# A change to a kernel

A Trainium2 kernel in Tile for eight cores. Each change is traced through the code before it is run; then its result is given, and at the end why.

## The inputs

From the reference program:

~~~python
D_MODEL = 1024
BATCH = 1
SEQ = 512
DEPTH = 2
CHUNK = 64
N_META = 16
N_A_LAYERS = DEPTH // 2
N_B_LAYERS = DEPTH - N_A_LAYERS
S5_GROUP = 16
S5_GROUPS = D_MODEL // S5_GROUP
S5_STATE = 64
S5_MIN_STEP = 1e-3
S5_MAX_STEP = 1e-1
N_HEADS = 16
N_KV_HEADS = 4
HEAD_DIM = 64
GQ = N_HEADS // N_KV_HEADS
WINDOW = 128
WINDOW_CHUNKS = WINDOW // CHUNK
FFN_DIM = 2816
CONV_WIDTH = 3
RMS_EPS = 1e-6
NEG_INF = -1e30
kernel_name = 'yoco_s5_swa_sink_convffn_meta'
_drawn_inputs = setup_float32
def setup_float32(seed: int = 0) -> dict:
    key = jax.random.key(0)
    ks = jax.random.split(key, 24)
    nrm = jax.random.normal
    f32 = jnp.float32
    D, F, G, P, Hc = D_MODEL, FFN_DIM, S5_GROUPS, S5_STATE, S5_GROUP
    qd, kvd = N_HEADS * HEAD_DIM, 2 * N_KV_HEADS * HEAD_DIM
    n_idx = jnp.arange(P, dtype=f32)
    return {
        'x': nrm(ks[0], (BATCH, SEQ, D), f32),
        'meta': nrm(ks[1], (N_META, D), f32),
        's5_norm': 1.0 + 0.02 * nrm(ks[2], (N_A_LAYERS, D), f32),
        's5_lambda_re': -0.5 + 0.01 * nrm(ks[3], (N_A_LAYERS, G, P), f32),
        's5_lambda_im': math.pi * n_idx + 0.01 * nrm(ks[4], (N_A_LAYERS, G, P), f32),
        's5_log_step': jax.random.uniform(ks[5], (N_A_LAYERS, G), f32, math.log(S5_MIN_STEP), math.log(S5_MAX_STEP)),
        's5_b_re': nrm(ks[6], (N_A_LAYERS, G, P, Hc), f32) * (2 * Hc) ** -0.5,
        's5_b_im': nrm(ks[7], (N_A_LAYERS, G, P, Hc), f32) * (2 * Hc) ** -0.5,
        's5_c_re': nrm(ks[8], (N_A_LAYERS, G, Hc, P), f32) * (2 * P) ** -0.5,
        's5_c_im': nrm(ks[9], (N_A_LAYERS, G, Hc, P), f32) * (2 * P) ** -0.5,
        's5_d': nrm(ks[10], (N_A_LAYERS, D), f32),
        's5_w_glu': nrm(ks[11], (N_A_LAYERS, D, 2 * D), f32) * D ** -0.5,
        'kv_norm': 1.0 + 0.02 * nrm(ks[12], (D,), f32),
        'w_kv': nrm(ks[13], (D, kvd), f32) * D ** -0.5,
        'attn_norm': 1.0 + 0.02 * nrm(ks[14], (N_B_LAYERS, D), f32),
        'w_q': nrm(ks[15], (N_B_LAYERS, D, qd), f32) * D ** -0.5,
        'sinks': 0.5 * nrm(ks[16], (N_B_LAYERS, N_HEADS), f32),
        'w_o': nrm(ks[17], (N_B_LAYERS, qd, D), f32) * qd ** -0.5,
        'ffn_norm': 1.0 + 0.02 * nrm(ks[18], (DEPTH, D), f32),
        'ffn_w_up': nrm(ks[19], (DEPTH, D, 2 * F), f32) * D ** -0.5,
        'ffn_conv': nrm(ks[20], (DEPTH, CONV_WIDTH, 2 * F), f32) * CONV_WIDTH ** -0.5,
        'ffn_w_down': nrm(ks[21], (DEPTH, F, D), f32) * F ** -0.5,
        'final_norm': 1.0 + 0.02 * nrm(ks[22], (D,), f32),
    }
def setup_float32(seed=0):
    import zlib
    import numpy as np
    out = dict(_drawn_inputs(seed))
    spreads = {}
    factors = {'s5_norm': 5.671,
     's5_lambda_re': 8.0,
     's5_b_re': 2.898,
     's5_b_im': 2.92,
     's5_c_re': 2.888,
     's5_c_im': 2.876,
     'kv_norm': 8.0,
     'attn_norm': 8.0,
     'sinks': 4.288,
     'ffn_norm': 2.784,
     'final_norm': 2.825}
    for name, (base, spread) in spreads.items():
        noise = np.random.default_rng([zlib.crc32(name.encode()), seed]).standard_normal(out[name].shape)
        drawn = base * np.exp(spread * noise) if base else spread * noise
        out[name] = __import__('jax').numpy.asarray(drawn.astype(out[name].dtype))
    for name, factor in factors.items():
        out[name] = (out[name] * factor).astype(out[name].dtype)
    return out
def setup_inputs():
    return {k: jnp.asarray(v).astype(jnp.bfloat16) for k, v in setup_float32(0).items()}
~~~

## The kernel

This version passes the check below. Parts that the changes do not touch are left out, as marked.

~~~python
import math
import concourse.bass as bass
from concourse import mybir
BF = mybir.dt.bfloat16
HF = mybir.dt.float16
F32 = mybir.dt.float32
I32 = mybir.dt.int32
AF = mybir.ActivationFunctionType
ALU = mybir.AluOpType
AX = mybir.AxisListType
CORES = ("core_a", "core_b", "hbm")
GROUPS = [list(range(8))]
STARTS = [0, 144, 272, 400]
SIZES = [144, 128, 128, 128]
NQ = len(SIZES)
FT = [(0, 128), (128, 128), (256, 96)]
# ... lines 17 to 37 left out
class Kernel:
    def __init__(self, tc, ins, outs, pool, ps_up, ps_blk, ps_ms):
        self.tc, self.nc, self.ins = tc, tc.nc, ins
# ... lines 41 to 45 left out
        self.between = []
    def sb(self, shape, dtype, name):
        self.count += 1
        return self.pool.tile(shape, dtype, name=f"{name}_{self.count}")
# ... lines 50 to 54 left out
    def sc(self, shape, dtype, tag):
        self.count += 1
        return self.pools["sc"].tile(shape, dtype, tag=tag, name=f"{tag}_{self.count}")
    def ps(self, kind, dtype=F32):
        self.count += 1
        return self.pools[kind].tile(
            [128, 512 if dtype == F32 else 1024], dtype, tag=kind, name=f"ps_{kind}_{self.count}"
        )
    def send(self, dst, src, **pattern):
        sem = self.cc.sems[self.sent]
        self.sent += 1
        inc = self.cc.remote_dma_broadcast_einops(dst, src, remote_sem=sem, **pattern)
        self.cc.wait_inc(sem, inc, acquire=[dst])
    def gather(self, dst, src):
        self.send(dst, src, repeat="R p f -> S p R f")
    def alltoall(self, dst, src):
        self.send(dst, src, rearrange="R p S f -> S p R f")
    def constants(self):
# ... lines 73 to 76 left out
        g_.affine_select(
            out=self.identf[:], in_=self.identf[:], compare_op=ALU.not_equal, fill=1.0,
            base=0, pattern=[[-1, 128]], channel_multiplier=1,
        )
        self.ident = self.sb([128, 128], HF, "ident")
# ... lines 82 to 103 left out
    def load_small(self):
        nc, ins = self.nc, self.ins
        self.pid = nc.sync.partition_id()
# ... lines 107 to 112 left out
        nc.scalar.dma_start(out=self.ls[:], in_=ins["s5_log_step"].rearrange("o g -> g o"))
        nc.scalar.dma_start(out=self.lam[:, 0, :], in_=ins["s5_lambda_re"][0])
        self.b1 = self.sb([128, 8, 16], BF, "b1")
        self.b2 = self.sb([128, 8, 16], BF, "b2")
        bre = ins["s5_b_re"][0].rearrange("g p h -> p g h")
        bim = ins["s5_b_im"][0].rearrange("g p h -> p g h")
# ... lines 119 to 121 left out
        nc.sync.dma_start(out=self.gbc[:], in_=ins["s5_norm"].broadcast_to([128, 128]))
# ... lines 123 to 125 left out
        nc.sync.dma_start(out=self.cn[:, 0, :], in_=ins["s5_c_re"][0].rearrange("g h p -> (g h) p"))
        nc.sync.dma_start(out=self.cn[:, 1, :], in_=ins["s5_c_im"][0].rearrange("g h p -> (g h) p"))
        self.dbc = self.sb([16, 128], BF, "dbc")
        nc.sync.dma_start(out=self.dbc[:], in_=ins["s5_d"].broadcast_to([16, 128]))
        self.gr = self.sb([40, 128], BF, "gr")
        row = lambda ap: ap.rearrange("o (b p) -> (o b) p", p=128)
        nc.sync.dma_start(out=self.gr[0:8], in_=row(ins["attn_norm"]))
        nc.sync.dma_start(out=self.gr[8:16], in_=ins["kv_norm"].rearrange("(b p) -> b p", p=128))
        nc.sync.dma_start(out=self.gr[16:32], in_=row(ins["ffn_norm"]))
        nc.sync.dma_start(out=self.gr[32:40], in_=ins["final_norm"].rearrange("(b p) -> b p", p=128))
        self.skb = self.sb([128, 1], BF, "skb")
        nc.sync.dma_start(out=self.skb[0:64], in_=ins["sinks"][:, 0:1].broadcast_to([64, 1]))
        nc.sync.dma_start(out=self.skb[64:128], in_=ins["sinks"][:, 1:2].broadcast_to([64, 1]))
        self.cvr = self.sb([6, 2, 352], BF, "cvr")
        cv = ins["ffn_conv"].rearrange("l t f -> (l t) f")
        for v in range(2):
            nc.sync.dma_start(out=self.cvr[:, v, :], in_=cv[:, bass.ds(self.pid * 352 + v * 2816, 352)])
    def after(self, dma, ins):
        if ins is not None:
            self.tc.add_manual_dep(
                dma.ins, ins.ins.name,
                mybir.DependencyInfo(mybir.DependencyClass.Sync, mybir.DependencyReason.DATA), reason="load later",
            )
    def weight_tiles(self):
        self.wg = self.sb([128, 8, 2, 128], BF, "wg")
        self.wkv = self.sb([128, 8, 2, 64], BF, "wkv")
        self.wq = self.sb([128, 8, 128], BF, "wq")
# ... lines 153 to 165 stand in the diff
        for v in range(2):
            self.after(nc.sync.dma_start(out=self.wg[:, :, v, :], in_=glu[:, :, bass.ds(pid * 128 + v * 1024, 128)]), gate)
        wkv = ins["w_kv"].rearrange("(k p) n -> p k n", p=128)
        for v in range(2):
            self.after(nc.sync.dma_start(
# ... lines 171 to 177 stand in the diff
        t = lambda n, dt=F32: self.sb([parts, free], dt, name + n)
        x, h, y, w, u, y1, w1, u1 = t("x"), t("h", I32), t("y"), t("w"), t("u"), t("y1"), t("w1"), t("u1")
        v.tensor_scalar(x[:], ss, 1.0 / 1024.0, EPS, op0=ALU.mult, op1=ALU.add)
        yield
        v.tensor_single_scalar(h[:], x[:].bitcast(I32), 1, op=ALU.logical_shift_right)
        yield
        v.tensor_scalar(y[:].bitcast(I32), h[:], -1, 0x5F3759DF, op0=ALU.mult, op1=ALU.add)
        yield
        v.tensor_mul(w[:], x[:], y[:])
        yield
        v.tensor_mul(u[:], w[:], y[:])
        yield
        v.scalar_tensor_tensor(y1[:], u[:], -3.0, y[:], op0=ALU.add, op1=ALU.mult)
        yield
        v.scalar_tensor_tensor(w1[:], u[:], -3.0, w[:], op0=ALU.add, op1=ALU.mult)
        yield
        v.tensor_mul(u1[:], w1[:], y1[:])
        yield
        yield from out(u1, y1)
    def tick(self, n=1):
        while n and self.between:
            if next(self.between[0], self) is self:
                self.between.pop(0)
            else:
                n -= 1
    def drain(self):
        while self.between:
            self.tick()
    def mainbufs(self):
        self.ht = self.sb([128, 66, 8], BF, "ht")
        self.allp = self.sb([128, 8, 8], F32, "s5allp")
        self.bufs = {
            tag: [self.sb([128, size * SIZES[q] // 128], HF, f"{tag}{q}") for q in range(NQ)]
            for tag, size in (("ha", 1024), ("rc", 1024), ("r1", 128), ("part", 1024))
        }
        self.bufs["og"] = [self.sb([128, 8, 256 if SIZES[q] > 128 else 128], BF, f"og{q}") for q in range(NQ)]
        self.gt = [self.sb([128, SIZES[q]], HF, f"gt{q}") for q in range(NQ)]
    def s5(self):
# ... lines 216 to 227 left out
        tp = self.ps("ms", BF)
        for i in (2, 0, 1):
            pe.transpose(tp[:, i * 8:(i + 1) * 8], rows[:, i].rearrange("g d p -> g (d p)"), self.identb[0:8, 0:8])
        dt, lre, lim, xr, th = small("dt"), small("lre"), small("lim"), small("xr"), small("th")
# ... lines 232 to 252 left out
        mx, tt, rn, fr, mag = t3("mx", 16), t3("tt", 16), t3("rn", 16), t3("fr", 16), t3("mag", 16)
# ... lines 254 to 277 left out
        tcc = self.ps("ms", BF)
# ... lines 279 to 306 left out
        gate = v.reduce_sum(tot[:], self.allp[:].rearrange("p r j -> p j r"), axis=AX.X)
# ... lines 308 to 314 left out
        tick = self.tick
# ... lines 316 to 335 left out
        self.drain()
# ... lines 337 to 348 left out
        tm = self.ps("ms", HF)
# ... lines 350 to 352 left out
        tu = self.ps("ms", HF)
# ... lines 354 to 388 left out
            pb, pw = self.ps("up"), self.ps("up")
# ... lines 390 to 394 left out
        for hf in range(2):
            pk = self.ps("blk")
# ... lines 397 to 405 left out
        tx = self.ps("ms", BF)
# ... lines 407 to 426 left out
            py = self.ps("blk")
# ... lines 428 to 437 left out
        tg = self.ps("ms", HF)
# ... lines 439 to 442 left out
        for q in range(NQ):
            c0, nc_ = STARTS[q] // 8, SIZES[q] // 8
# ... lines 445 to 451 left out
    def layer_params(self):
        nc = self.nc
        keep, self.pool = self.pool, self.main
        tg = self.ps("ms", BF)
        nc.tensor.transpose(tg[:, 0:40], self.gr[:], self.identb[0:40, 0:40])
        self.gain = self.sb([128, 40], F32, "gain")
        nc.vector.tensor_scalar(self.gain[:], tg[:, 0:40], 0.0625, None, op0=ALU.mult)
        tcv = self.ps("ms", BF)
        for m, (f0, fn) in enumerate(FT):
            for v in range(2):
                i = (m * 2 + v) * 6
                nc.tensor.transpose(tcv[0:fn, i:i + 6], self.cvr[:, v, f0:f0 + fn], self.identb[0:6, 0:6])
# ... lines 464 to 466 left out
        for m, (f0, fn) in enumerate(FT):
            nc.vector.tensor_copy(self.cw[0:fn, m, 0, :], tv[0:fn, m, 0, :])
            nc.vector.tensor_scalar(self.cw[0:fn, m, 1, :], tv[0:fn, m, 1, :], 0.5, None, op0=ALU.mult)
        self.grep = []
        for i in (16, 24, 32):
            t = self.sb([128, 8, 18], F32, "grep")
            nc.gpsimd.tensor_copy(t[:], self.gain[:, i:i + 8].unsqueeze(2).broadcast_to([128, 8, 18]))
            self.grep.append(t)
# ... lines 475 to 477 left out
        self.diagonals(0)
        self.pool = keep
    def diagonals(self, l):
        self.nc.gpsimd.tensor_mul(
            self.diag[l][:], self.ident[:].unsqueeze(1).unsqueeze(1).broadcast_to([128, 3, 3, 128]),
            self.cw[:, :, 0, 3 * l:3 * l + 3].unsqueeze(3).broadcast_to([128, 3, 3, 128]))
    def qkv_params(self):
        nc = self.nc
        keep, self.pool = self.pool, self.main
        self.wq16 = self.sb([128, 8, 128], HF, "wq16")
        self.wkv16 = self.sb([128, 8, 2, 64], HF, "wkv16")
        wide = lambda i: self.gain[:, i:i + 8].unsqueeze(2).broadcast_to([128, 8, 128])
        nc.gpsimd.tensor_mul(self.wkv16[:].rearrange("p k v d -> p k (v d)"), self.wkv[:].rearrange("p k v d -> p k (v d)"), wide(8))
        nc.gpsimd.tensor_mul(self.wq16[:], self.wq[:], wide(0))
        self.pool = keep
# ... lines 493 to 500 stand in the diff
                nc.gpsimd.memset(tab[64 * hd:64 * hd + 64, r:r + 1], -(2.0 ** (-(2 * r + hd + 1) / 2)))
# ... lines 502 to 515 stand in the diff
        nc.vector.tensor_max(dist[:, 0:64], dist[:, 0:64], dist[:, 128:192])
# ... lines 517 to 528 stand in the diff
        self.weven = [self.sb([128, 64], HF, f"weven{q}") for q in range(NQ)]
        self.wodd = [self.sb([128, 64], HF, f"wodd{q}") for q in range(NQ)]
        self.vm = self.sb([16, 64], HF, "vm")
        self.qz, self.fo = [], []
        for q in range(NQ):
            ng = 3 if q == 0 else 2
            qz = self.sb([128, ng, 128], HF, f"qz{q}")
            nc.gpsimd.memset(qz[0:64, :, 64:128], 0.0)
            nc.gpsimd.memset(qz[64:128, :, 0:64], 0.0)
            self.qz.append(qz)
            fo = self.sb([128, 256 if SIZES[q] > 128 else 128], BF, f"fo{q}")
            if SIZES[q] > 128:
                nc.gpsimd.memset(fo[64:128], 0.0)
            self.fo.append(fo)
        self.pool = keep
    def glu(self, q):
        nc = self.nc
        N, n = SIZES[q], SIZES[q] // 8
        pu = self.ps("up")
        for v in range(2):
            for k in range(8):
                nc.tensor.matmul(pu[:, v * 256:v * 256 + N], self.wg[:, k, v, :], self.ga[q][:, k, :], start=(k == 0), stop=(k == 7))
# ... lines 551 to 557 stand in the diff
            h1[:].rearrange("p s t -> p (s t)"), hv[:], 0.5,
            self.ht[:, c0:c0 + N // 8, :].rearrange("p c j -> p (c j)"), op0=ALU.mult, op1=ALU.add)
        r1 = self.exbuf("r1", q, [8, n])
        self.alltoall(r1, h1[:])
        return r1
    def stats(self, q, sq):
        n = SIZES[q] // 8
        pss = self.ps("ms")
        for b in range(8):
            self.nc.tensor.matmul(pss[:, 0:n], self.ones[:], sq[:, b, :], start=(b == 0), stop=(b == 7))
        return pss[:, 0:n]
    def normed(self, q, sq, hg, name, hn):
        v = self.nc.vector
        n = SIZES[q] // 8
        wide = lambda t: t[:].unsqueeze(1).broadcast_to([128, 8, n])
        hy = self.sb([128, 8, n], F32, name + "hy")
        def finish(t, y):
            v.tensor_mul(hy[:], hg, wide(y))
            yield
            v.scalar_tensor_tensor(hn, wide(t), -12.0, hy[:], op0=ALU.add, op1=ALU.mult)
            yield
        return self.rsqrt_steps(self.stats(q, sq), 128, n, name + "rs", finish)
    def norm(self, q, h, grep, name):
        nc = self.nc
        n = SIZES[q] // 8
        sq = self.sb([128, 8, n], HF, name + "sq")
        nc.scalar.activation(sq[:], h, AF.Square)
        if grep is not None:
            hg = self.sb([128, 8, n], F32, name + "hg")
            nc.vector.tensor_mul(hg[:], h, grep[:, :, 0:n])
            h = hg[:]
        yield
        hn = self.sb([128, 8, n], HF, name + "hn")
        yield from self.normed(q, sq, h, name, hn[:])
        ha = self.exbuf("ha", q, [8, 8, n])
        self.gather(ha.rearrange("p r b t -> p r (b t)"), hn[:].rearrange("p b t -> p (b t)"))
        self.st[q] = ha
    def scatter(self, q, mms):
        nc = self.nc
        N, n = SIZES[q], SIZES[q] // 8
        part = self.exbuf("part", q, [8, 8, n])
        for bi, (b0, nb) in enumerate(((0, 3), (3, 3), (6, 2))):
            pb = self.ps("blk")
            for b in range(nb):
                for i, (lhsT, rhs) in enumerate(mms):
                    nc.tensor.matmul(pb[:, b * 144:b * 144 + N], lhsT(b0 + b), rhs, start=(i == 0), stop=(i == len(mms) - 1))
            src = pb[:, 0:432].rearrange("p (b c) -> p b c", c=144)[:, 0:nb, 0:N].rearrange("p b (s t) -> p b s t", s=8)
# ... lines 605 to 610 stand in the diff
        self.alltoall(rc.rearrange("p r b t -> p r (b t)"), part.rearrange("p r b t -> p r (b t)"))
        return rc
    def reduce(self, q, rc, h, name):
        nc = self.nc
        n = SIZES[q] // 8
        ph = self.ps("ms")
        for r in range(8):
            nc.tensor.matmul(ph[:, 0:8 * n], self.ident[:], rc[:, r].rearrange("p b t -> p (b t)"), start=(r == 0), stop=(r == 7))
        hs = self.sb([128, 8, n], F32, name + "h")
        nc.vector.tensor_add(hs[:], ph[:, 0:8 * n].rearrange("p (b t) -> p b t", b=8), h)
        return hs[:]
    def ffn_up(self, q, l, m):
        nc = self.nc
        ha = self.st[q]
        N, t0 = SIZES[q], STARTS[q]
        f0, fn = FT[m]
        pu = self.ps("up")
        pv = pu[0:fn, 0:512].rearrange("p (v c) -> p v c", v=2)
        for g in range(2):
            for k in range(8):
                nc.tensor.matmul(
                    pv[:, g, 0:N].rearrange("p (s t) -> p s t", s=8),
                    self.wu[l][:, k, g, f0:f0 + fn], ha[:, :, k, :], start=(k == 0), stop=(k == 7),
                )
        nc.scalar.copy(self.ups[0:fn, m, :, 2 + t0:2 + t0 + N], pv[:, :, 0:N])
        a2 = self.sc([128, 144], F32, "cva")[:, 0:N]
        nc.scalar.mul(a2[0:fn], pv[:, 1, 0:N], self.cw[0:fn, m, 1, 3 * l + 2:3 * l + 3])
        return a2
    def ffn_conv(self, q, l, m, a2, act):
        nc = self.nc
        v = nc.vector
        N, t0 = SIZES[q], STARTS[q]
        f0, fn = FT[m]
        tap = lambda t: self.cw[0:fn, m, 1, 3 * l + t:3 * l + t + 1]
        x = lambda t: self.ups[0:fn, m, 1, t0 + t:t0 + t + N]
        pc = self.ps("blk")
        for t in range(3):
            nc.tensor.matmul(pc[0:fn, 0:N], self.diag[l][0:fn, m, t, 0:fn], self.ups[0:fn, m, 0, t0 + t:t0 + t + N],
                             start=(t == 0), stop=(t == 2))
        th = self.sc([128, 144], F32, "cvth")[:, 0:N]
        nc.scalar.activation(th[0:fn], pc[0:fn, 0:N], AF.Tanh, scale=0.5)
        a1 = self.sc([128, 144], F32, "cvb")[:, 0:N]
        v.scalar_tensor_tensor(a1[0:fn], x(1), tap(1), a2[0:fn], op0=ALU.mult, op1=ALU.add)
        self.tick()
        a0 = self.sc([128, 144], HF, "cvc")[:, 0:N]
        v.scalar_tensor_tensor(a0[0:fn], x(0), tap(0), a1[0:fn], op0=ALU.mult, op1=ALU.add)
        self.tick()
# ... lines 658 to 695 stand in the diff
        if q == 0:
            nc.tensor.transpose(pv[0:16, 64:128], self.vk[64:128, 0:16], self.ident[64:128, 64:128])
            v.tensor_copy(self.vm[:], pv[0:16, 64:128])
        v.tensor_copy(self.wodd[q][:], pv[:, 0:64])
# ... lines 700 to 769 stand in the diff
                nc.tensor.matmul(o, self.vm[:], ptm[:, gi, 64 * hd:64 * hd + on], start=True, stop=(kw == 0), skip_group_check=True)
                if kw:
# ... lines 772 to 777 stand in the diff
    def final(self, q, h):
        nc = self.nc
        n = SIZES[q] // 8
        nm = f"fin{q}"
        sq = self.sb([128, 8, n], HF, nm + "sq")
        nc.scalar.activation(sq[:], h, AF.Square)
        hg = self.sb([128, 8, n], F32, nm + "hg")
        nc.vector.tensor_mul(hg[:], h, self.grep[2][:, :, 0:n])
        yield
        hn = self.sb([128, n, 8], HF, nm + "hn")
        yield from self.normed(q, sq, hg[:], nm, hn[:].rearrange("p t b -> p b t"))
        halves = 2 if n * 8 > 128 else 1
        rows = n * 8 // halves
        pt = self.ps("ms", HF)
        for i in range(halves):
            nc.tensor.transpose(pt[0:rows, i * 128:(i + 1) * 128], hn[:].rearrange("p t b -> p (t b)")[:, i * rows:(i + 1) * rows], self.ident[:])
        ot = self.fo[q]
        nc.vector.tensor_copy(ot[0:rows], pt[0:rows, 0:halves * 128])
        og = self.bufs["og"][q]
        self.gather(og[:], ot[:])
        out = self.out[0]
        base = STARTS[q] - 16
        if halves == 1:
            dst = out[base:base + 8 * n].rearrange("t d -> (t d)").rearrange("(r m c) -> m r c", r=8, c=128)
            nc.sync.dma_start(out=dst, in_=og[:])
        else:
            hn2 = n // 2
            for i in range(2):
                b = base + n + hn2 * i
                dst = out[b:b + 7 * n].rearrange("t d -> (t d)").rearrange("(r m c) -> m r c", r=7, c=128)
                nc.sync.dma_start(out=dst[0:rows], in_=og[0:rows, 1:8, i * 128:(i + 1) * 128])
            k = n - 16
            nc.sync.dma_start(out=out[0:k].rearrange("t d -> (t d)").rearrange("(m c) -> m c", c=128),
                              in_=og[(hn2 - k) * 8:hn2 * 8, 0, 128:256])
# ... lines 812 to 816 left out
    def run(self):
# ... lines 818 to 822 left out
        shared = [self.allp[:]] + [t[:] for tag in ("ha", "rc", "r1", "og") for t in self.bufs[tag]]
        with tc.collective(replica_groups=GROUPS, shared_outs=shared, sems=1 + 9 * NQ) as cc:
            self.cc = cc
            self.body()
    def body(self):
        tc = self.tc
        self.main = self.pool
        with tc.sbuf_pool(name="s5", bufs=1) as p5:
            self.pool = p5
            self.s5()
# ... lines 833 to 925 stand in the diff
        tc.psum_pool(name="pup", bufs=2) as ps_up,
        tc.psum_pool(name="pblk", bufs=3) as ps_blk,
        tc.psum_pool(name="pms", bufs=3) as ps_ms,
    ):
        Kernel(tc, ins, outs, pool, ps_up, ps_blk, ps_ms).build()
~~~

## The check

Each version is built for the chip and then run in the instruction-level simulator with its race detector on. The run must end, and the outputs must be finite and agree with the reference within bounds. A version can fail by a data race, a semaphore race, a deadlock, NaN or inf, wrong values, a read of memory that it has not written, or a refusal by the build. The simulator fills memory that was never written with NaN and refuses most reads of bytes that still belong to an earlier tile. Tile gives a tile its slot at its first write; tiles of one tag take their slots in the order in which the code first writes them, while other ready work may be reordered; a deadlock over slots is found when the kernel is built.

## Change 1, to the kernel above

~~~diff
--- before.py
+++ after.py
@@ -153,13 +153,15 @@
         self.wo = self.sb([128, 1024], BF, "wo")
         self.wu = [self.sb([128, 8, 2, 352], BF, "wu") for l in range(2)]
         self.wd = [self.sb([128, 3, 1024], BF, "wd") for l in range(2)]
-    def load_ffn(self, l, gate):
+    def load_ffn_part(self, l, i, gate):
         nc, ins, pid = self.nc, self.ins, self.pid
-        up = ins["ffn_w_up"][l].rearrange("(k p) n -> p k n", p=128)
-        for v in range(2):
-            self.after(nc.sync.dma_start(out=self.wu[l][:, :, v, :], in_=up[:, :, bass.ds(pid * 352 + v * 2816, 352)]), gate)
-        self.after(nc.sync.dma_start(out=self.wd[l][:, 0:2, :], in_=ins["ffn_w_down"][l, 0:256].rearrange("(k p) n -> p k n", p=128)), gate)
-        self.after(nc.sync.dma_start(out=self.wd[l][0:96, 2, :], in_=ins["ffn_w_down"][l, 256:352]), gate)
+        if i < 2:
+            up = ins["ffn_w_up"][l].rearrange("(k p) n -> p k n", p=128)
+            self.after(nc.sync.dma_start(out=self.wu[l][:, :, i, :], in_=up[:, :, bass.ds(pid * 352 + i * 2816, 352)]), gate)
+        elif i == 2:
+            self.after(nc.sync.dma_start(out=self.wd[l][:, 0:2, :], in_=ins["ffn_w_down"][l, 0:256].rearrange("(k p) n -> p k n", p=128)), gate)
+        elif i == 3:
+            self.after(nc.sync.dma_start(out=self.wd[l][0:96, 2, :], in_=ins["ffn_w_down"][l, 256:352]), gate)
     def load_weights(self, gate):
         nc, ins, pid = self.nc, self.ins, self.pid
         glu = ins["s5_w_glu"][0].rearrange("(k p) n -> p k n", p=128)
@@ -171,7 +173,8 @@
                 out=self.wkv[:, :, v, :], in_=wkv[:, :, bass.ds((pid // 2) * 64 + v * 256, 64)]
             ), gate)
         self.after(nc.sync.dma_start(out=self.wq[:], in_=ins["w_q"][0].rearrange("(k p) n -> p k n", p=128)), gate)
-        self.load_ffn(0, gate)
+        for i in range(4):
+            self.load_ffn_part(0, i, gate)
         self.after(nc.sync.dma_start(out=self.wo[:], in_=ins["w_o"][0]), gate)
     def rsqrt_steps(self, ss, parts, free, name, out):
         v = self.nc.vector
@@ -493,8 +496,6 @@
     def attn_params(self):
         nc = self.nc
         keep, self.pool = self.pool, self.main
-        self.sink = self.sb([128, 1], F32, "sink")
-        nc.gpsimd.tensor_copy(self.sink[:], self.skb[:])
         tab = self.sb([128, 8], F32, "slopetab")
         for r in range(8):
             for hd in range(2):
@@ -502,14 +503,15 @@
         slope = self.sb([128, 1], F32, "slope")
         nc.sync.dma_start(out=slope[:], in_=tab[:, bass.ds(self.pid, 1)])
         di = self.sb([128, 64], I32, "di")
-        mi = self.sb([128, 9, 16], I32, "mi")
+        mi = self.sb([128, 9, 17], I32, "mi")
+        nc.gpsimd.memset(mi[:, :, 16:17], 0)
         for hd in range(2):
             h = slice(64 * hd, 64 * hd + 64)
             nc.gpsimd.iota(di[h], pattern=[[-1, 64]], base=0, channel_multiplier=1)
-            nc.gpsimd.iota(mi[h, 0:8, :], pattern=[[64, 8], [-1, 16]], base=16, channel_multiplier=1)
-            nc.gpsimd.iota(mi[h, 8, :], pattern=[[-1, 16]], base=0, channel_multiplier=1)
-        dist = self.sb([128, 192 + 144], F32, "dist")
-        dm = dist[:, 192:336].rearrange("p (c k) -> p c k", c=9)
+            nc.gpsimd.iota(mi[h, 0:8, 0:16], pattern=[[64, 8], [-1, 16]], base=16, channel_multiplier=1)
+            nc.gpsimd.iota(mi[h, 8, 0:16], pattern=[[-1, 16]], base=0, channel_multiplier=1)
+        dist = self.sb([128, 192 + 153], F32, "dist")
+        dm = dist[:, 192:345].rearrange("p (c k) -> p c k", c=9)
         nc.gpsimd.tensor_copy(dist[:, 0:64], di[:])
         nc.gpsimd.tensor_scalar(dist[:, 64:128], dist[:, 0:64], 64.0, None, op0=ALU.add)
         nc.gpsimd.tensor_scalar(dist[:, 128:192], dist[:, 0:64], -1.0, None, op0=ALU.mult)
@@ -517,12 +519,13 @@
         nc.gpsimd.tensor_copy(dist[:, 128:192], dist[:, 0:64])
         nc.gpsimd.tensor_copy(dm, mi[:])
         ng = self.sb([128, 16], F32, "ng")
-        nc.gpsimd.tensor_scalar(ng[:], dm[:, 8, :], -1.0, None, op0=ALU.mult)
-        nc.vector.tensor_max(dm[:, 8, :], dm[:, 8, :], ng[:])
+        nc.gpsimd.tensor_scalar(ng[:], dm[:, 8, 0:16], -1.0, None, op0=ALU.mult)
+        nc.vector.tensor_max(dm[:, 8, 0:16], dm[:, 8, 0:16], ng[:])
         nc.gpsimd.tensor_scalar(dist[:], dist[:], slope[:], None, op0=ALU.mult)
-        self.bhi = self.sb([128, 336], HF, "bhi")
+        nc.gpsimd.tensor_copy(dm[:, :, 16:17], self.skb[:].unsqueeze(1).broadcast_to([128, 9, 1]))
+        self.bhi = self.sb([128, 345], HF, "bhi")
         nc.gpsimd.tensor_copy(self.bhi[:], dist[:])
-        self.blo = self.sb([128, 336], HF, "blo")
+        self.blo = self.sb([128, 345], HF, "blo")
         nc.gpsimd.tensor_sub(self.blo[:], dist[:], self.bhi[:])
         self.k2 = self.sb([128, 528], HF, "k2")
         self.vk = self.sb([128, 528], HF, "vk")
@@ -551,7 +554,7 @@
         th = self.sb([128, N], F32, f"gth{q}")
         nc.scalar.activation(th[:], pu[:, 256:256 + N], AF.Tanh, scale=0.5)
         hv = self.sb([128, N], F32, f"ghv{q}")
-        self.glu_done = nc.vector.scalar_tensor_tensor(hv[:], th[:], 1.0, pu[:, 0:N], op0=ALU.add, op1=ALU.mult)
+        nc.vector.scalar_tensor_tensor(hv[:], th[:], 1.0, pu[:, 0:N], op0=ALU.add, op1=ALU.mult)
         h1 = self.sb([128, 8, n], HF, f"h1{q}")
         c0 = STARTS[q] // 8
         nc.vector.scalar_tensor_tensor(
@@ -605,6 +608,7 @@
             dst = part[:, :, b0:b0 + nb, :].rearrange("p s b t -> p b s t")
             if bi == 1:
                 nc.vector.tensor_copy(dst, src)
+                self.tick()
             else:
                 nc.scalar.copy(dst, src)
         rc = self.exbuf("rc", q, [8, 8, n])
@@ -658,38 +662,78 @@
         sg = self.sc([128, 144], HF, "cvsg")[:, 0:N]
         v.scalar_tensor_tensor(sg[0:fn], th[0:fn], 1.0, pc[0:fn, 0:N], op0=ALU.add, op1=ALU.mult)
         self.tick()
-        v.tensor_mul(act[0:fn, m, :], sg[0:fn], a0[0:fn])
+        return v.tensor_mul(act[0:fn, m, :], sg[0:fn], a0[0:fn])
     def ffn_down(self, q, l, act):
         mms = [
             (lambda b, m=m, fn=fn: self.wd[l][0:fn, m, b * 128:(b + 1) * 128], act[0:fn, m, :])
             for m, (f0, fn) in enumerate(FT)
         ]
         return self.scatter(q, mms)
-    def attention(self, q, ha):
+    def attention(self, q):
         nc = self.nc
         v, a = nc.vector, nc.scalar
-        N, n, t0 = SIZES[q], SIZES[q] // 8, STARTS[q]
+        ha = self.st[q]
+        N, t0 = SIZES[q], STARTS[q]
         nm = f"at{q}"
-        pq = self.ps("up")
+        pk, pq = self.ps("up"), self.ps("blk")
         for k in range(8):
-            nc.tensor.matmul(pq[:, 256:256 + N].rearrange("p (s t) -> p s t", s=8), self.wkv16[:, k].rearrange("p v d -> p (v d)"),
+            nc.tensor.matmul(pk[:, 0:N].rearrange("p (s t) -> p s t", s=8), self.wkv16[:, k].rearrange("p v d -> p (v d)"),
                              ha[:, :, k, :], start=(k == 0), stop=(k == 7))
         for k in range(8):
             nc.tensor.matmul(pq[:, 0:N].rearrange("p (s t) -> p s t", s=8), self.wq16[:, k, :], ha[:, :, k, :], start=(k == 0), stop=(k == 7))
-        v.tensor_copy(self.k2[0:64, t0:t0 + N], pq[0:64, 256:256 + N])
-        a.copy(self.k2[64:128, t0:t0 + N], pq[0:64, 256:256 + N])
-        v.tensor_copy(self.vk[64:128, t0:t0 + N], pq[64:128, 256:256 + N])
+        a.copy(self.k2[0:64, t0:t0 + N], pk[0:64, 0:N])
+        a.copy(self.k2[64:128, t0:t0 + N], pk[0:64, 0:N])
+        a.copy(self.vk[64:128, t0:t0 + N], pk[64:128, 0:N])
         qz = self.qz[q]
         for hd in range(2):
             h = slice(64 * hd, 64 * hd + 64)
             c0 = N - 128
-            dst, src = qz[h, 0:2, h], pq[h, c0:N].rearrange("p (g c) -> p g c", g=2)
-            if hd:
-                v.tensor_scalar(dst, src, 0.125, None, op0=ALU.mult)
-            else:
-                a.mul(dst, src, 0.125)
+            v.tensor_scalar(qz[h, 0:2, h], pq[h, c0:N].rearrange("p (g c) -> p g c", g=2), 0.125, None, op0=ALU.mult)
+            self.tick()
             if q == 0:
                 v.tensor_scalar(qz[h, 2, h], pq[h, 0:64], 0.125, None, op0=ALU.mult)
+        yield
+        blk = lambda b: (16 + 64 * b, 64)
+        if q == 0:
+            groups = [
+                ([blk(0)], 0, (0, 64), 16),
+                ([(16, 128)], 1, (64, 192), 80),
+                ([], 8, None, 0),
+            ]
+        else:
+            c = 2 * q
+            groups = [
+                ([blk(c), blk(c - 1)], c, (0, 128), 0),
+                ([(16 + 64 * c, 128)], c + 1, (64, 192), 64),
+            ]
+        ng = len(groups)
+        sp = self.ps("ms")
+        for gi, (keys, mb, wb, oc) in enumerate(groups):
+            base = gi * 145
+            for i, src in enumerate((self.bhi, self.blo)):
+                nc.tensor.matmul(sp[:, base:base + 17], self.ident[:], src[:, 192 + 17 * mb:209 + 17 * mb], start=(gi == 0 and i == 0), stop=False, skip_group_check=True)
+                if wb is not None:
+                    nc.tensor.matmul(sp[:, base + 17:base + 17 + wb[1] - wb[0]], self.ident[:], src[:, wb[0]:wb[1]], start=False, stop=False, skip_group_check=True)
+        kws = []
+        for gi, (keys, mb, wb, oc) in enumerate(groups):
+            base = gi * 145
+            col = base + 17
+            for (k0, kn) in keys:
+                nc.tensor.matmul(sp[:, col:col + kn], qz[:, gi, :], self.k2[:, k0:k0 + kn], start=False, stop=True, skip_group_check=True)
+                col += kn
+            nc.tensor.matmul(sp[:, base:base + 16], qz[:, gi, :], self.k2[:, 0:16], start=False, stop=True, skip_group_check=True)
+            kws.append(col - base - 17)
+        neg = self.sb([128, ng], F32, nm + "neg")
+        if q == 0:
+            for gi in range(ng):
+                v.reduce_max(neg[:, gi:gi + 1], sp[:, gi * 145:gi * 145 + 17 + kws[gi]], axis=AX.X, negate=True)
+        else:
+            v.reduce_max(neg[:], sp[:, 0:290].rearrange("p (g k) -> p g k", g=2), axis=AX.X, negate=True)
+        pr = self.sb([128, ng, 145], HF, nm + "pr")
+        sm = self.sb([128, ng], F32, nm + "sm")
+        for gi in range(ng):
+            w = 17 + kws[gi]
+            a.activation(pr[:, gi, 0:w], sp[:, gi * 145:gi * 145 + w], AF.Exp, bias=neg[:, gi:gi + 1], accum_out=sm[:, gi:gi + 1])
         r0 = t0 + N - 128
         pv = self.ps("ms", HF)
         nc.tensor.transpose(pv[:, 0:64], self.vk[64:128, r0:r0 + 128], self.ident[64:128, 64:128])
@@ -700,70 +744,34 @@
         v.tensor_copy(self.weven[q][0:64], pv[0:64, 0:64])
         if q + 1 < NQ:
             v.tensor_copy(self.weven[q + 1][64:128], pv[64:128, 0:64])
-        yield
-        blk = lambda b: (16 + 64 * b, 64)
-        if q == 0:
-            groups = [
-                (16, [(0, 16), blk(0)], 0, (0, 64), 16),
-                (80, [(0, 16), (16, 128)], 1, (64, 192), 80),
-                (0, [(0, 16)], 8, None, 0),
-            ]
-        else:
-            c = 2 * q
-            groups = [
-                (0, [(0, 16), blk(c), blk(c - 1)], c, (0, 128), 0),
-                (64, [(0, 16), (16 + 64 * c, 128)], c + 1, (64, 192), 64),
-            ]
-        ng = len(groups)
-        sp = self.ps("ms")
-        width = []
-        for gi, (qc, keys, mb, wb, oc) in enumerate(groups):
-            base = gi * 144
-            w = sum(k[1] for k in keys)
-            width.append(w)
-            for i, src in enumerate((self.bhi, self.blo)):
-                nc.tensor.matmul(sp[:, base:base + 16], self.ident[:], src[:, 192 + 16 * mb:208 + 16 * mb], start=(gi == 0 and i == 0), stop=False, skip_group_check=True)
-                if wb is not None:
-                    nc.tensor.matmul(sp[:, base + 16:base + w], self.ident[:], src[:, wb[0]:wb[1]], start=False, stop=False, skip_group_check=True)
-            col = base
-            for (k0, kn) in keys:
-                nc.tensor.matmul(sp[:, col:col + kn], qz[:, gi, :], self.k2[:, k0:k0 + kn], start=False, stop=True, skip_group_check=True)
-                col += kn
-        mx = self.sb([128, ng], F32, nm + "mx")
-        if q == 0:
-            for gi in range(ng):
-                v.reduce_max(mx[:, gi:gi + 1], sp[:, gi * 144:gi * 144 + width[gi]], axis=AX.X)
-        else:
-            v.reduce_max(mx[:], sp[:, 0:288].rearrange("p (g k) -> p g k", g=2), axis=AX.X)
-        neg = self.sb([128, ng], F32, nm + "neg")
-        v.tensor_scalar(neg[:], mx[:], self.sink[:], -1.0, op0=ALU.max, op1=ALU.mult)
-        pr = self.sb([128, ng, 144], HF, nm + "pr")
-        sm = self.sb([128, ng], F32, nm + "sm")
-        for gi in range(ng):
-            a.activation(pr[:, gi, 0:width[gi]], sp[:, gi * 144:gi * 144 + width[gi]], AF.Exp, bias=neg[:, gi:gi + 1], accum_out=sm[:, gi:gi + 1])
-        es = self.sb([128, ng], F32, nm + "es")
-        a.activation(es[:], neg[:], AF.Exp, bias=self.sink[:])
-        v.tensor_add(sm[:], sm[:], es[:])
         ri = self.sb([128, ng], F32, nm + "ri")
         v.reciprocal(ri[:], sm[:])
+        self.tick()
         for gi in range(ng):
-            w = width[gi]
+            w = 17 + kws[gi]
             v.tensor_scalar(pr[:, gi, 0:w], pr[:, gi, 0:w], ri[:, gi:gi + 1], None, op0=ALU.mult)
         yield
-        pt = self.ps("ms", HF)
+        pt, pm = self.ps("ms", HF), self.ps("blk", HF)
         ptw = self.sb([128, ng, 128], HF, nm + "ptw")
         ptm = self.sb([16, ng, 128], HF, nm + "ptm")
         for gi in range(ng):
-            kw = width[gi] - 16
-            nc.tensor.transpose(pt[0:16, (4 + gi) * 128:(5 + gi) * 128], pr[:, gi, 0:16], self.ident[:])
+            kw = kws[gi]
             if kw:
-                nc.tensor.transpose(pt[0:kw, gi * 128:(gi + 1) * 128], pr[:, gi, 16:16 + kw], self.ident[:])
-                v.tensor_copy(ptw[0:kw, gi, :], pt[0:kw, gi * 128:(gi + 1) * 128])
-        a.copy(ptm[:], pt[0:16, 512:512 + ng * 128].rearrange("p (g c) -> p g c", g=ng))
+                nc.tensor.transpose(pt[0:kw, gi * 128:(gi + 1) * 128], pr[:, gi, 17:17 + kw], self.ident[:])
+        for gi in range(ng):
+            nc.tensor.transpose(pm[0:16, gi * 128:(gi + 1) * 128], pr[:, gi, 0:16], self.ident[:])
+        if q == 0:
+            for gi in range(2):
+                v.tensor_copy(ptw[0:kws[gi], gi, :], pt[0:kws[gi], gi * 128:(gi + 1) * 128])
+        else:
+            v.tensor_copy(ptw[:], pt[:, 0:256].rearrange("p (g c) -> p g c", g=2))
+        a.copy(ptm[:], pm[0:16, 0:ng * 128].rearrange("p (g c) -> p g c", g=ng))
+        self.tick()
+        yield
         po = self.ps("ms")
-        for gi, (qc, keys, mb, wb, oc) in enumerate(groups):
-            kw = width[gi] - 16
-            on = 16 if kw == 0 else 64
+        for gi, (keys, mb, wb, oc) in enumerate(groups):
+            kw = kws[gi]
+            on = 64 if kw else 16
             vw = self.weven[q] if gi == 0 else self.wodd[q]
             for hd in range(2):
                 o = po[64 * hd:64 * hd + 64, oc:oc + on]
@@ -772,6 +780,7 @@
                     nc.tensor.matmul(o, vw[0:kw, :], ptw[0:kw, gi, 64 * hd:64 * hd + 64], start=False, stop=True, skip_group_check=True)
         ot = self.sb([128, N], HF, nm + "ot")
         v.tensor_copy(ot[:], po[:, 0:N])
+        self.tick()
         yield
         self.st[q] = self.scatter(q, [(lambda b: self.wo[:, b * 128:(b + 1) * 128], ot[:])])
         yield
@@ -833,93 +842,120 @@
             self.pool = self.main
         with (
             tc.sbuf_pool(name="late", bufs=1, reuse_waits="tile") as late,
-            tc.sbuf_pool(name="sc", bufs=4, reuse_waits="tile") as sc,
+            tc.sbuf_pool(name="sc", bufs=6, reuse_waits="tile") as sc,
         ):
             self.pool = late
             self.pools["sc"] = sc
             self.layers()
-    def ffn(self, l):
-        acts, a2s = {}, {}
-        scope = self.nc.named_scope
-        def up(q, m):
-            with scope(f"up{l}.{q}.{m}"):
-                a2s[q, m] = self.ffn_up(q, l, m)
-        def conv(q, m):
-            if m == 0:
-                acts[q] = self.sb([128, 3, SIZES[q]], HF, f"act{l}_{q}")
-            with scope(f"conv{l}.{q}.{m}"):
-                self.ffn_conv(q, l, m, a2s.pop((q, m)), acts[q])
-        def down(q):
-            with scope(f"down{l}.{q}"):
-                self.st[q] = self.ffn_down(q, l, acts[q])
-        return up, conv, down
     def reduced(self, q, stage):
-        with self.nc.named_scope(f"red{stage}.{q}"):
-            self.hr[q] = self.reduce(q, self.st[q], self.hr[q], f"r{stage}{q}")
+        self.hr[q] = self.reduce(q, self.st[q], self.hr[q], f"r{stage}{q}")
+    def parts(self, q):
+        w = SIZES[q] / 128
+        first = ("g", 1.06 * w, {})
+        out = [first]
+        def norm(s, after, wait):
+            out.append((f"s{s}", 0.1, {after: wait}))
+            out.append((f"n{s}", 0.0, {f"s{s}": 1.2}))
+        def ffn(l, after):
+            out.append((f"u{l}0", 1.06 * w, {after: 3.4}))
+            out.append((f"u{l}1", 1.06 * w, {f"u{l}0": 0.0}))
+            out.append((f"c{l}0", 0.2 * w, {f"u{l}0": 0.8}))
+            out.append((f"u{l}2", 1.06 * w, {f"u{l}1": 0.0}))
+            out.append((f"c{l}1", 0.2 * w, {f"u{l}1": 0.8, f"c{l}0": 0.0}))
+            out.append((f"c{l}2", 0.2 * w, {f"u{l}2": 0.8, f"c{l}1": 0.0}))
+            out.append((f"d{l}", 1.6 * w, {f"c{l}2": 1.4}))
+        norm(1, "g", 3.6)
+        ffn(0, "n1")
+        out.append(("r2", 0.53 * w, {"d0": 3.6}))
+        norm(2, "r2", 1.0)
+        out.append(("a0", 1.06 * w, {"n2": 3.4}))
+        out.append(("a1", 0.7, {"a0": 0.9}))
+        out.append(("a2", 0.35, {"a1": 2.4}))
+        out.append(("a3", 0.45, {"a2": 0.8}))
+        out.append(("a4", 0.53 * w, {"a3": 0.6}))
+        out.append(("r3", 0.53 * w, {"a4": 3.6}))
+        norm(3, "r3", 1.0)
+        ffn(1, "n3")
+        out.append(("r4", 0.53 * w, {"d1": 3.6}))
+        norm(4, "r4", 1.0)
+        return out
+    def order(self):
+        todo, tail = {}, {}
+        for q in range(NQ):
+            parts = self.parts(q)
+            for name, time, needs in parts:
+                needs = {(n, q): wait for n, wait in needs.items()}
+                if name == "g":
+                    needs = {("g", q - 1): 0.0} if q else {}
+                elif q and name[0] in "ua" and name != "a4":
+                    needs[name, q - 1] = 0.0
+                todo[name, q] = (time, needs)
+        for key in reversed(list(todo)):
+            tail.setdefault(key, todo[key][0])
+        changed = True
+        while changed:
+            changed = False
+            for key, (time, needs) in todo.items():
+                for need, wait in needs.items():
+                    length = tail[key] + wait + todo[need][0]
+                    if length > tail[need]:
+                        tail[need], changed = length, True
+        done, clock, result = {}, 0.0, []
+        while todo:
+            ready = {
+                key: max([done[n] + wait for n, wait in needs.items()], default=0.0)
+                for key, (time, needs) in todo.items() if all(n in done for n in needs)
+            }
+            now = [key for key, t in ready.items() if t <= clock]
+            if not now:
+                clock = min(ready.values())
+                continue
+            key = max(now, key=lambda k: tail[k] - 6.5 * k[1])
+            clock += todo.pop(key)[0]
+            done[key] = clock
+            result.append(key)
+        return result
     def layers(self):
         self.st = [None] * NQ
         self.hr = [None] * NQ
-        scope = self.nc.named_scope
-        for q in range(NQ):
-            with scope(f"glu.{q}"):
-                self.hr[q] = self.glu(q)
-        self.load_ffn(1, self.glu_done)
-        for q in range(NQ):
-            with scope(f"norm1.{q}"):
-                self.between.append(self.norm(q, self.hr[q], self.grep[0], f"n1{q}"))
-                self.drain()
+        nc = self.nc
         self.attn_params()
-        def ffn_phase(l, stage, after, tail):
-            up, conv, down = self.ffn(l)
-            for q in range(NQ + 2):
-                for m in range(3):
-                    if q < NQ:
-                        up(q, m)
-                    if 0 <= q - 1 < NQ:
-                        if m == 0:
-                            conv(q - 1, 2)
-                        if m == 1:
-                            down(q - 1)
-                    if q < NQ and m:
-                        conv(q, m - 1)
-                    if m == 0 and q >= 2:
-                        self.reduced(q - 2, stage)
-                        self.between.append(after(q - 2))
+        acts, a2s, attn, norms = {}, {}, {}, {}
+        grep = {"1": self.grep[0], "2": None, "3": self.grep[1]}
+        for name, q in self.order():
+            kind, s = name[0], name[1:]
+            with nc.named_scope(f"{name}.{q}"):
+                if kind == "g":
+                    self.hr[q] = self.glu(q)
+                elif kind == "s":
+                    norms[q] = self.final(q, self.hr[q]) if s == "4" else self.norm(q, self.hr[q], grep[s], f"n{s}{q}")
+                    self.between.append(norms[q])
+                    self.tick(2)
+                elif kind == "n":
+                    while norms[q] in self.between:
                         self.tick()
-                        if q >= NQ:
-                            self.drain()
-                if q == 1 and l == 0:
-                    self.diagonals(1)
-                if q >= NQ:
-                    tail(q - NQ)
-            self.drain()
-        attn = {}
-        def go(a):
-            with scope(f"attn.{a}"):
-                if a not in attn:
-                    attn[a] = self.attention(a, self.st[a])
-                next(attn[a])
-        def attn_start(i):
-            if i == 0:
-                go(0)
-                go(0)
-            else:
-                go(1), go(0), go(1), go(0)
-        ffn_phase(0, 2, lambda q: self.norm(q, self.hr[q], None, f"n2{q}"), attn_start)
-        for a in range(2, NQ + 2):
-            if a < NQ:
-                go(a)
-            if a - 1 < NQ:
-                go(a - 1)
-            if a < NQ:
-                go(a)
-            self.reduced(a - 2, 3)
-            self.between.append(self.norm(a - 2, self.hr[a - 2], self.grep[1], f"n3{a - 2}"))
-            self.tick()
-            if a - 1 < NQ:
-                go(a - 1)
-            self.drain()
-        ffn_phase(1, 4, lambda q: self.final(q, self.hr[q]), lambda i: None)
+                elif kind == "u":
+                    l, m = int(s[0]), int(s[1])
+                    a2s[l, q, m] = self.ffn_up(q, l, m)
+                elif kind == "c":
+                    l, m = int(s[0]), int(s[1])
+                    if m == 0:
+                        acts[l, q] = self.sb([128, 3, SIZES[q]], HF, f"act{l}_{q}")
+                    done = self.ffn_conv(q, l, m, a2s.pop((l, q, m)), acts[l, q])
+                    if l == 0 and m == 0:
+                        self.load_ffn_part(1, q, done)
+                elif kind == "d":
+                    l = int(s)
+                    self.st[q] = self.ffn_down(q, l, acts[l, q])
+                    if l == 0 and q == 1:
+                        self.diagonals(1)
+                elif kind == "r":
+                    self.reduced(q, s)
+                elif kind == "a":
+                    if s == "0":
+                        attn[q] = self.attention(q)
+                    next(attn[q])
+        self.drain()
 def kernel(tc, ins, outs):
     with (
         tc.sbuf_pool(name="sb", bufs=1) as pool,
~~~

### Trace

1. The hunks in order.
- `load_ffn` becomes `load_ffn_part(l, i, gate)`: four DMAs into `wu[l]` (v=0, v=1), `wd[l][:,0:2]`, `wd[l][0:96,2]`. `load_weights` loops i over 0..3.
- `attn_params`: `sink` goes; `mi` is [128,9,17], `dist`, `bhi` and `blo` 345 wide; the sink fills column 16 of each group of 17.
- `glu` loses `glu_done`; `scatter` gains a `tick`; `ffn_conv` returns its last multiply.
- `attention`: `pk` in "up", `pq` in "blk", score stride 145, negated maxima, `pm` in "blk", new yields.
- `sc` bufs go from 4 to 6; `ffn` and the phase loops are replaced by `parts`, `order` and a dispatch in `layers`.

2. Is each byte of the wider bias table written before it is read? `memset(mi[:, :, 16:17], 0)` fills column 16; the iotas fill `[h, 0:8, 0:16]` and `[h, 8, 0:16]` for both halves. That is 9×17 = 153 columns, and 192+153 = 345. `ng` takes 16 columns of `dm[:, 8, 0:16]`. The slope multiply covers all of `dist`; `tensor_copy(dm[:, :, 16:17], self.skb[:]...)` comes after it, so the sink is unscaled. Then `bhi` rounds `dist` and `blo` takes the remainder. From `ng` on, each step overlaps its predecessor's bytes, so Tile orders them, even across Q7 cores. `skb` is filled in `load_small`, head 0 in rows 0:64 and head 1 in 64:128, which matches the score rows. Nothing reads `self.sink` now. Closed.

3. Scores, q=0: bases 0, 145, 290; the last reaches 307 (group 2 is 17 wide), inside 512 fp32. The first bias matmul, `start=(gi == 0 and i == 0)`, clears the bits of the whole bank on four quadrants. Other first writes find clear bits and overwrite; later ones add, as the Trainium skill's PSUM page states. Group 0: bias 0..17 and 17..81, keys `blk(0)` in 17..81, meta keys in 0..16. Group 1: 162..290 with keys (16,128). Group 2: 290..307, no window. `kws` = [64, 128, 0].
For q=1: c=2, keys (144,64) and (80,64), bias (0,128); group 1 keys (144,128), bias (64,192). Widths are 145 each, so 0:290 is wholly written.
Column 16 gets only matmuls with `stop=False`. Is reading it illegal? The PSUM page says `last_mm` has no effect and a synchronised read in mid-group is allowed; the matmuls carry `skip_group_check=True`. Closed as far as the printed lines show.

4. Softmax arithmetic. `reduce_max(..., negate=True)` must give -max; the maximum now includes column 16, so it equals the old max over scores and sink. `Exp` with `bias=neg` and `accum_out` sums scores plus exp(sink - max), which is the old `sm + es`. The values are equal. The negate keyword's builder support is not printed. Group 2's queries 16..63 are real projections and finite. `pr` columns beyond the width are not read: normalisation takes `0:w`, transposes take 0:16 and 17:17+kw. Column 17 starts at byte 34, a multiple of two, and group stride 290 bytes is even, so SBUF element alignment holds.

5. Transposes. `pt` is [128,1024] HF; q=0 writes [0:64, 0:128] and [0:128, 128:256], and copies exactly those. For q≥1 both have kw=128, so `pt[:, 0:256]` is full. `pm[0:16, 0:ng*128]` gets ng transposes. `ptw` group 2 is unused because `if kw:` guards it. PV matmuls start and finish each (group, half) in turn; a later start clears bits only, not finished data. Closed.

6. Generator count: yields follow the projection, probabilities, transposes, `ot` and `scatter`. Five `next` calls, a0..a4, meet five yields: no StopIteration. `weven[q+1][64:128]` is written in a1 of q and read in a3 of q+1; `needs[name, q-1]` orders a1 and then a3. `vm` and `k2[:, 0:16]` likewise come from q=0 first.

7. The list schedule could read layer 1 weights before their load is traced, since part i is loaded at c00 of chunk i. Model times: g.0 ends at 1.19, s1.0 starts about 4.8, n1.0 about 6.1, u00.0 about 9.5. Chunk 0 then needs 3.6 for ups, about 0.8+0.2+1.4+1.8 through d0, 3.6+0.6 for r2, 1.0+0.1+1.2+3.4 before a0, about 8 through a4, then 3.6+0.6+1.0+0.1+1.2+3.4: u10.0 no earlier than about 45. The other chunks' ups sum to about 9.5, their downs to about 4.8; ready work is never skipped for idleness, so c00.3 and d0.1 fall before about 34. Thus `wu[1]`, `wd[1]` (parts 2 and 3 at chunks 2 and 3) and `diagonals(1)` precede u10.0, c10.0 and d1.0. Closed with a wide margin.

8. `ups` is shared by both layers. c0m of q+1 reads the last two columns of chunk q, and no explicit need makes u1m of q wait for it. By step 7, u1 of any chunk is past 45 and c0m.3 is before about 34. Within a layer, c{l}m.q needs u{l}m.q, which needs u{l}m.q-1. Values hold.

9. Ticks. `norms[q]` is drained at "n" before u or a0 reads `st[q]`. A norm finishing early sets `st[q]` after "r" consumed the old one, with nothing of chunk q between. No generator in `between` calls `tick`, so none re-enters. `stats` and the first `tensor_scalar` run in the same step, so `pss` is not held across a yield.

10. Slots. `pu`, `pk`, `pq`, `pc`, `sp`, `pv`, `pt`, `pm` and `po` are each last read within the part that writes them; ticks in between take only "ms" tiles already finished or self-contained. "cva" crosses from u to c: after u00, u01, u02 of one chunk, c00 outranks the next chunk's u by the 6.5 offset, so about three to five are live against six bufs. No cycle appears.
Space: 576·3+288·2 = 2304 bytes per buf, two more bufs are 4608. The whole total cannot be formed from the printed lines.

11. Cross-core reuse. `ha[q]` is rewritten by a peer's n2 only after its r2, which needs this core's `part`, which needs its u0 products; a0 to a4 chain likewise for n3. `rc[q]` is read by `reduce` before the norm that lets peers produce the next part. Each send takes the next semaphore; per chunk the visible sends are r1, three ha, three rc and og; the s5 lines are left out. `order` is deterministic and does not depend on the core, so indices match.

12. Load gates: `done` is a DVE instruction already traced, and no c00 needs a layer 1 weight, so no loop arises. The `fo`, `qz` and `vk` tiles still come from `attn_params`, now called before any reader.

13. No fault stands. The riskiest new access is the read of `wd[1]` in d1.0, closed by `self.load_ffn_part(1, q, done)` at c00.3, traced long before it. Residual doubts are the negate keyword, the unstopped column 16 and the unseen space total. The forecast is a pass.

Verdict before the run: it passes the check (chance of passing: 82 in 100).

### Result

The version passed the check.

## Why change 1 passed

A near version deadlocked:

~~~text
concourse.bass_interp.DeadlockException: Deadlock detected!
Tile cva_274_1148 (needed by I-1149, InstActivation from kernel.py::641) is waiting for a slot of tag 'cva' of pool 'sc' (bufs=4); all of that tag's slots are held by cva_266_1064, cva_268_1085, cva_270_1106, cva_272_1127.
Tile ps_up_293_1216 (needed by I-1217, InstMatmult from kernel.py::635) is waiting for a slot of tag 'up' of pool 'pup' (bufs=2); all of that tag's slots are held by ps_up_273_1130, ps_up_291_1195.
If the tiles on a line above must be live at the same time, raise bufs= for their tag or give some of them another tag.
[cut]
~~~

From that version to this one:

~~~diff
--- before.py
+++ after.py
@@ -843,5 +843,5 @@
         with (
             tc.sbuf_pool(name="late", bufs=1, reuse_waits="tile") as late,
-            tc.sbuf_pool(name="sc", bufs=4, reuse_waits="tile") as sc,
+            tc.sbuf_pool(name="sc", bufs=6, reuse_waits="tile") as sc,
         ):
             self.pool = late
@@ -911,5 +911,5 @@
                 clock = min(ready.values())
                 continue
-            key = max(now, key=lambda k: tail[k])
+            key = max(now, key=lambda k: tail[k] - 6.5 * k[1])
             clock += todo.pop(key)[0]
             done[key] = clock
@@ -920,4 +920,5 @@
         self.hr = [None] * NQ
         nc = self.nc
+        self.attn_params()
         acts, a2s, attn, norms = {}, {}, {}, {}
         grep = {"1": self.grep[0], "2": None, "3": self.grep[1]}
@@ -934,6 +935,4 @@
                     while norms[q] in self.between:
                         self.tick()
-                    if name == "n1" and q == NQ - 1:
-                        self.attn_params()
                 elif kind == "u":
                     l, m = int(s[0]), int(s[1])
~~~

The tightest place is the tag `cva`. `ffn_up` first writes a `cva` tile and `ffn_conv` last reads it, in the line that makes `a1`. Every up traced before its conv therefore keeps one slot.

In the near version the key was `tail[k]` alone, with `bufs=4`. Its message shows five `cva` tiles, 266 to 274 in steps of two, with room only for each up's own `ps_up` between them. That means five ups in a row and no conv. The last of them finds all four slots held, its `ps_up_273` stays held, and `ps_up_293` then waits as well. By hand, `order` with that key puts six ups before the first conv: `u00`, `u01`, `u02` of chunk 0, `u00`, `u01` of chunk 1 and `u00` of chunk 2. The counts 275 to 290 are then the sixteen tiles of chunk 0's three convs. So `cva_274` is likely the sixth, and the first tile, which the message does not list, was likely freed when `c00` made its `a1`. The part of the message shown does not say what keeps `c01` from freeing the next. From the code it is likely that the Tanh of `c00` stands behind I-1149 on ScalarE, and the `a1` of `c01` behind the `sg` that reads that Tanh on VectorE.

In the passing version `tail[k] - 6.5 * k[1]` ranks chunk 0's `c00` and `c01` above chunk 1's `u00`, so by hand the first run holds three tiles. `bufs=6` would hold even the six ups that the near key puts first. Which edit alone suffices is not run. Moving `attn_params` is likely not the cure, since `n1` of the last chunk already came at 9.27, before `u00.0` at 9.49. The limit comes from the message: slots of one tag are finite.

On a chip. No chip run of this version is shown, and a pass in the simulator leaves that open.

The trace in hindsight. The forecast was right. Step 10 decided it: it named the 6.5 offset and the six bufs against the live `cva` tiles. Its "about three to five are live" was an estimate, not a trace of `order`. By hand the count at the first convs is three, and later chunks were not recounted. The result settles the open doubts of step 13: the negate keyword builds, column 16 without a stop is accepted, and the space fits, all in the build and simulator only. Step 11 left the s5 sends open because those lines are left out. "No cycle appears" in step 10 rested on reading the order rather than on running it.

To carry over. When a change lets a computed order decide which parts are traced first, run that order by hand and count how many tiles of each tag stay live between their writer part and their last reader part, against bufs.
